# A change to a kernel

A Trainium2 kernel in Tile. Each change is traced through the code before it is run; then its result is given, and at the end why.

## The inputs

From the reference program:

~~~python
D_MODEL = 1024
BATCH = 1
SEQ = 1024
DEPTH = 1
DEC_BATCH = 1
DEC_SEQ = 64
PAST_LEN = 512
CHUNK = 64
Q_BLOCK = 128
NORM_EPS = 1e-6
SSM_D_INNER = 2 * D_MODEL
SSM_HEAD_DIM = 64
SSM_HEADS = SSM_D_INNER // SSM_HEAD_DIM
SSM_GROUPS = 4
SSM_HEADS_PER_GROUP = SSM_HEADS // SSM_GROUPS
SSM_D_STATE = 128
SSM_CONV = 4
SSM_CONV_DIM = SSM_D_INNER + 2 * SSM_GROUPS * SSM_D_STATE
DT_MIN = 1e-3
DT_MAX = 1e-1
ATT_HEADS = 8
ATT_HEAD_DIM = 64
ATT_QK_WIDTH = 2 * ATT_HEADS * ATT_HEAD_DIM
ATT_V_WIDTH = ATT_HEADS * 2 * ATT_HEAD_DIM
ROPE_THETA = 500000.0
ROT_DIM = ATT_HEAD_DIM // 4
D_FF = 2816
FFN_CONV = 3
IN_SIZES = (SSM_D_INNER, SSM_CONV_DIM, SSM_HEADS, ATT_QK_WIDTH, ATT_QK_WIDTH, ATT_V_WIDTH, D_MODEL, D_MODEL)
IN_WIDTH = sum(IN_SIZES)
kernel_name = "hybrid_ssd_diffattn_convffn_stream_step"
~~~

The reference program's inputs, by name, type and shape:

~~~text
x_prompt: float32 [1, 1024, 1024]
x_sample: float32 [1, 64, 1024]
cache_k: float32 [1, 1, 512, 16, 64]
cache_v: float32 [1, 1, 512, 8, 128]
state_ssm: float32 [1, 1, 32, 64, 128]
state_ssm_conv: float32 [1, 1, 3, 3072]
state_ffn_conv: float32 [1, 1, 2, 2816]
norm_mix_w: float32 [1, 1024]
w_in: float32 [1, 1024, 10272]
ssm_conv_w: float32 [1, 4, 3072]
ssm_conv_b: float32 [1, 3072]
ssm_dt_bias: float32 [1, 32]
ssm_a_log: float32 [1, 32]
ssm_d: float32 [1, 32]
ssm_norm_w: float32 [1, 2048]
q_norm_w: float32 [1, 64]
k_norm_w: float32 [1, 64]
lambda_q1: float32 [1, 64]
lambda_k1: float32 [1, 64]
lambda_q2: float32 [1, 64]
lambda_k2: float32 [1, 64]
subln_w: float32 [1, 128]
w_branch_ssm: float32 [1, 2048, 1024]
w_branch_attn: float32 [1, 1024, 1024]
w_out: float32 [1, 1024, 1024]
norm_ffn_w: float32 [1, 1024]
w_up: float32 [1, 1024, 5632]
ffn_conv_w: float32 [1, 3, 2816]
ffn_conv_b: float32 [1, 2816]
w_down: float32 [1, 2816, 1024]
~~~

## The kernel

This version passes the check below. Parts that the changes do not touch are left out, as marked.

~~~python
import math
from itertools import chain
from contextlib import ExitStack
import concourse.bass as bass
import concourse.tile as tile
from concourse import mybir
from concourse._compat import with_exitstack
F32 = mybir.dt.float32
R32 = mybir.dt.float32r
AF = mybir.ActivationFunctionType
ALU = mybir.AluOpType
AX = mybir.AxisListType
PSUM = bass.MemoryType.PSUM
DRAM = bass.MemoryType.DRAM
P = 128
D = 1024
KT = D // P
TP, TS = 1024, 64
T = TP + TS
PAST = 512
WIDE = ((0, 384), (384, 384), (768, 320))
EPS = 1e-6
LAMBDA_INIT = 0.8 - 0.6 * math.exp(0.0)
NEG = -1.0e30
DFF = 2816
FT = DFF // P
NORM = (128, 256, 192, 192, 192, 128)
LN_EXP = "natural_log_exp_and_others"
DOWN = (8, 6, 8)
QW = T // 4
ROWS = dict(fa=4, fb=4, fu=4, fs=2, fp=3, fh=2)
PARTS = ("b11", "t2", "b21", "t3", "t1", "t4", "b22")
FPADW = 2 + TP + 2 + TS
FCONVW = FPADW - 2
CONV_TILES = 24
B_Q, B_K, B_V, B_Z, B_X, B_G = 0, 8, 16, 20, 36, 60
WMAX = 4 * (256 + 16)
ATT_ORDER = (7, 0, 6, 1, 5, 2, 8, 4, 3)
BG = 8
TURNS = ((0, 1), (2,), (3,), (4,), (5,), (6, 7))
QR = 10
QSQ = 1
BF = 3
NXR = 4
NSQ = 3
QUICK = 400
AT = 4
AHEAD_IN = 100
AHEAD = 100
ZR = 3
LAST = 200
ATT_STEPS = 1.9
SCAN_STEPS = 1.5
BRANCH_AT = 4
def group(g):
    return 16 + g, 20 + g, *range(4 * g, 4 * g + 4)
ORDER = (("g", (15, 14)), ("z", range(4)), ("c", group(0)), ("g", range(13, 7, -1)), ("c", group(1)), ("c", group(2)),
         ("z", range(4, 8)), ("c", group(3)), ("z", range(8, 16)), ("g", range(7, 1, -1)))
O_MIX, O_FFN, O_CW, O_CB, O_SN, O_D = 0, 8, 16, 112, 136, 152
O_QN, O_KN, O_FW, O_FB, O_CS = 168, 176, 184, 250, 272
O_FS, O_DTB, O_AL, O_SUB, O_LAM = 344, 388, 420, 452, 580
N_PRM = 836
@with_exitstack
def hybrid_layer(ctx: ExitStack, tc: tile.TileContext, xT, prm, cst, rope, wvd, win, wbs, wba, wout, wup, wdn,
                 ckT, cv, st0, yT, kT, v, ssm, conv, ffn):
    nc = tc.nc
    V, S, G, PE = nc.vector, nc.scalar, nc.gpsimd, nc.tensor
    act = S.activation
    load = nc.sync.dma_start
    dram = ctx.enter_context(tc.tile_pool(name="dram", bufs=1, space=DRAM))
    cp = ctx.enter_context(tc.tile_pool(name="cp", bufs=1))
    def scratch(name, shape, dt=F32):
        return dram.tile(shape, dt, name=name, tag=name)
    q_st, k_st = (scratch(n, [2 * D, T]) for n in ("q_st", "k_st"))
    c_st = scratch("c_st", [2 * D, PAST])
    m_sc, n_sc = scratch("m_sc", [D, T]), scratch("n_sc", [D, T])
# ... lines 77 to 82 left out
    par = cp.tile([P, N_PRM], F32, name="par")
    con = cp.tile([P, 4 * P], F32, name="con")
    ident, ones, tri, blk = (con[:, i * P : (i + 1) * P] for i in range(4))
    eps_t = cp.tile([P, 1], F32, name="eps_t")
    V.memset(eps_t, EPS)
    def col(o):
        return par[:, o : o + 1]
    pm = ctx.enter_context(tc.tile_pool(name="pm", bufs=2, space=PSUM))
    more, at_bank = (None, 0), 0
    def acc(w):
        nonlocal at_bank
        pool, n = more
        at_bank = (at_bank + 1) % (n + 2)
        pool, tag = (pool, "mx") if at_bank < n else (pm, "mm")
        t = pool.tile([P, 512], F32, name=tag, tag=tag)
        return t[:, :w]
    wp = tc.alloc_tile_pool(name="wp", bufs=1, side="right")
    xn_pool = tc.alloc_tile_pool(name="xn", bufs=1, side="right")
    def rows_by_part(name):
        return [[xn_pool.tile([P, KT, w], R32, name=f"{name}_{u}{x}", tag=f"{u}{x}") for u in ("hi", "lo")]
                for x, (c, w) in enumerate(WIDE)]
    xn = rows_by_part("xn")
    extra, turn, ahead, quick = None, 0, AHEAD_IN, QUICK
    def weights(block, k, m, pool=None):
        nonlocal turn
        if pool is None:
            turn = (turn + 1) % 3
        p, b = (pool, 1) if pool is not None else (extra, 1) if extra is not None and turn == 0 else (wp, 2)
        w = p.tile([P, WMAX], F32, name="w_f", tag="w_f", bufs=b)
        hi = p.tile([P, WMAX], R32, name="w_hi", tag="w_hi", bufs=b)
        lo = p.tile([P, WMAX], R32, name="w_lo", tag="w_lo", bufs=b)
        w, hi, lo = (t[:, : k * m].rearrange("p (k m) -> p k m", k=k) for t in (w, hi, lo))
        with tc.high_priority(ahead):
            load(out=w, in_=block.rearrange("p (k m) -> p k m", k=k))
            S.copy(hi, w)
            V.tensor_tensor(out=lo, in0=w, in1=hi, op=ALU.subtract)
        return hi, lo
    def product(ps, terms):
        n = len(terms)
        for i, (a_hi, a_lo, b_hi, b_lo) in enumerate(terms):
            PE.matmul(ps, a_hi, b_hi, start=i == 0, stop=False)
            PE.matmul(ps, a_hi, b_lo, start=False, stop=False)
            PE.matmul(ps, a_lo, b_hi, start=False, stop=i == n - 1)
    def project(block, evac):
        w_hi, w_lo = weights(block, KT, P)
        for (c, w), (hi, lo) in zip(WIDE, xn):
            ps = acc(w)
            product(ps, [(w_hi[:, k], w_lo[:, k], hi[:, k], lo[:, k]) for k in range(KT)])
            with tc.high_priority(quick or ahead):
                evac(ps, c, w)
            yield
    def branch(stage, side, src, wts, gates, adds, out):
        parts = rows_by_part("b")
        for (c, w), (hi, lo) in zip(WIDE, parts):
            for k in range(8):
                if stage is None:
                    for u, t in enumerate((hi, lo)):
                        load(out=t[:, k].bitcast(F32), in_=src[D * u + P * k : D * u + P * (k + 1), c : c + w])
                else:
                    t = stage()[:, :w]
                    load(out=t, in_=src[P * k : P * (k + 1), c : c + w])
                    S.copy(hi[:, k], t)
                    V.tensor_tensor(out=lo[:, k], in0=t, in1=hi[:, k], op=ALU.subtract)
        for ms in TURNS:
            wt = [weights(wts[m], KT, P) for m in ms]
            for (c, w), (hi, lo) in zip(WIDE, parts):
                for m, (w_hi, w_lo) in zip(ms, wt):
                    beside = []
                    for d, r0 in ([(g_sc, gates)] if gates is not None else []) + [(d, 0) for d in adds]:
                        t = side()[:, :w]
                        load(out=t, in_=d[r0 + P * m : r0 + P * (m + 1), c : c + w])
                        beside.append(t)
                    to = beside[0] if beside else side()[:, :w]
                    ps = acc(w)
                    product(ps, [(w_hi[:, k], w_lo[:, k], hi[:, k], lo[:, k]) for k in range(KT)])
                    with tc.high_priority(ahead):
                        if not beside:
                            S.copy(to, ps)
                        elif not adds:
                            V.scalar_tensor_tensor(to, to, 1.0, ps, ALU.add, ALU.mult)
                        else:
                            V.tensor_tensor(out=beside[1], in0=beside[1], in1=ps, op=ALU.add)
                    if adds:
                        V.scalar_tensor_tensor(to, to, 1.0, beside[1], ALU.add, ALU.mult)
                        V.tensor_tensor(out=to, in0=to, in1=beside[2], op=ALU.add)
                    out(m, c, to)
                    yield
    def store(dst):
        return lambda m, c, t: load(out=dst[P * m : P * (m + 1), c : c + t.shape[1]], in_=t)
    def run(gen):
        for _ in gen:
            pass
    def rstd_of(pool, out, mean, w, tag, scale=1.0, top=384, t=None):
        t = t or [pool.tile([P, top], F32, name=f"{tag}{i}", tag=f"{tag}{i}") for i in range(2)]
        u, r = (x[: out.shape[0], :w] for x in t)
        act(u, mean, AF.Ln, bias=eps_t[: out.shape[0]], scale=scale)
        act(r, u, AF.Exp, scale=-0.5)
        act(u, r, AF.Square, scale=math.sqrt(0.5 * scale))
        V.scalar_tensor_tensor(u, mean, EPS / scale, u, ALU.add, ALU.mult)
        V.scalar_tensor_tensor(out, u, -1.5, r, ALU.add, ALU.mult)
    dq = tc.alloc_tile_pool(name="dq", bufs=1)
    nacum, decs = (dq.tile([P, 9, 32], F32, name=n) for n in ("nacum", "decs"))
    dtt = dq.tile([P, 2, 9, 32], F32, name="dtt")
    dt_tok, dtw = dtt[:, 0], dtt[:, 1]
    conv_o = dq.tile([P, CONV_TILES, 6], F32, name="conv_o")
    s1 = ExitStack()
    ps1 = s1.enter_context(tc.tile_pool(name="ps1", bufs=1, space=PSUM))
    more = s1.enter_context(tc.tile_pool(name="psx", bufs=3, space=PSUM)), 3
    def stat(w):
        t = ps1.tile([P, 512], F32, name="st", tag="st", bufs=3)
        return t[:, :w]
    st = tc.alloc_tile_pool(name="st", bufs=1, side="right")
    extra = tc.alloc_tile_pool(name="wx1", bufs=1, side="right")
    first = tc.alloc_tile_pool(name="wx0", bufs=1, side="right")
    with tc.tile_pool(name="nx", bufs=1) as nx:
        S.preload_act_table_set(LN_EXP)
        c = 0
        for x, w in enumerate(NORM):
            xc = nx.tile([P, KT, max(NORM)], F32, name="xc", tag="xc", bufs=3)
            ps = stat(w)
            for k in range(KT):
                load(out=xc[:, k, :w], in_=xT[:, k, c : c + w])
                if x == 0 and k == 3:
                    load(out=con, in_=cst)
            if x == 0:
                load(out=par, in_=prm)
                for a, b, by in ((O_MIX, O_CW, -1.0), (O_CW, O_SN, 0.5), (O_SN, O_D, -0.5), (O_QN, O_FW, -1.0)):
                    V.tensor_scalar_mul(par[:, a:b], par[:, a:b], by)
            for k in range(KT):
                sq = nx.tile([P, max(NORM)], F32, name="nsq", tag="nsq", bufs=NSQ)
                if k % 2:
                    (G if x else V).tensor_tensor(out=sq[:, :w], in0=xc[:, k, :w], in1=xc[:, k, :w], op=ALU.mult)
                else:
                    act(sq[:, :w], xc[:, k, :w], AF.Square)
                PE.matmul(ps, ones, sq[:, :w], start=k == 0, stop=k == KT - 1)
            rs = nx.tile([P, max(NORM)], F32, name="nrs", tag="nrs", bufs=2)
            rstd_of(nx, rs[:, :w], ps, w, "nn", 1.0 / D, max(NORM))
            for k in range(KT):
                xr = nx.tile([P, max(NORM)], F32, name="nxr", tag="nxr", bufs=NXR)
                (G if k % 3 == 2 else V).tensor_tensor(out=xr[:, :w], in0=xc[:, k, :w], in1=rs[:, :w], op=ALU.mult)
                hi, lo = (t[:, k, c % 384 : c % 384 + w] for t in xn[c // 384])
                act(hi, xr[:, :w], AF.Copy, scale=col(O_MIX + k))
                V.scalar_tensor_tensor(lo, xr[:, :w], col(O_MIX + k), hi, ALU.mult, ALU.subtract)
            c += w
    def staged(name):
        return st.tile([P, 384], F32, name=name, tag="zr", bufs=ZR)
    def values(f, dt=None, pools=(None, None)):
        m = 256 if dt is None else 272
        w2 = [weights(win[B_V + 2 * f - 4 + u] if dt is None else wvd[2 * f + u], 4, m, pools[u]) for u in range(2)]
        for i in range(9):
            n = min(P, T - i * P)
            ps = acc(m)[:n]
            hi, lo = (t[:, :, P * (i % 3) : P * (i % 3) + n] for t in xn[i // 3])
            product(ps, [(hi[:, k], lo[:, k],
                          w2[k // 4][0][:, k % 4], w2[k // 4][1][:, k % 4]) for k in range(KT)])
            vo = staged("vo")[:, :256]
            with tc.high_priority(quick or ahead):
                S.copy(vo[:n], ps[:, :256])
                if dt is not None:
                    V.tensor_tensor(out=dt[:n, i, 16 * f : 16 * f + 16], in0=ps[:, 256:],
                                    in1=par[:n, O_DTB + 16 * f : O_DTB + 16 * f + 16], op=ALU.add)
            load(out=v[P * i : P * i + n, 256 * f : 256 * (f + 1)], in_=vo[:n])
            yield
    V.memset(dtw[TS:, 8], 0.0)
    two = [values(0, dtw), values(1, dtw, (extra, first))]
    for _ in range(9):
        for u in two:
            next(u)
    quick = None
    first.release()
    with tc.tile_pool(name="qk", bufs=1) as qk:
        rp = qk.tile([P, 2, T], F32, name="rp")
        load(out=rp, in_=rope)
        wq8 = qk.tile([P, 8], F32, name="wq8")
        V.tensor_scalar_mul(wq8, par[:, O_QN : O_QN + 8], 0.125)
        def row(name, w=T):
            t = qk.tile([P, T], F32, name=name, tag="qr", bufs=QR)
            return t[:, :w]
        def split_out(src, j, n, to):
            hi = qk.tile([P, T], R32, name="qh", tag="qh", bufs=2)[:, :n]
            lo = qk.tile([P, T], R32, name="ql", tag="ql", bufs=2)[:, :n]
            S.copy(hi, src)
            V.tensor_tensor(out=lo, in0=src, in1=hi, op=ALU.subtract)
            for u, t in enumerate((hi, lo)):
                load(out=to[D * u + P * j : D * u + P * (j + 1), :], in_=t.bitcast(F32))
        def heads(blk0, wcol, to, plain):
            ss = row("ss")
            rows = [row("qr") for _ in range(KT)]
            def block(j):
                r = rows[j]
                def evac(ps, c, w):
                    S.copy(r[:, c : c + w], ps)
                    if j == 0:
                        act(ss[:, c : c + w], ps, AF.Square)
                    else:
                        sq = qk.tile([P, 384], F32, name="qsq", tag="qsq", bufs=QSQ)
                        act(sq[:, :w], ps, AF.Square)
                        V.tensor_tensor(out=ss[:, c : c + w], in0=ss[:, c : c + w], in1=sq[:, :w], op=ALU.add)
                return project(win[blk0 + j], evac)
            tiles = [block(j) for j in range(KT)]
            run(chain(*tiles))
            rs = qk.tile([P, T], F32, name="qrs", tag="qrs")
            for c, w in WIDE:
                ps = stat(w)
                PE.matmul(ps, blk, ss[:, c : c + w], start=True, stop=True)
                rstd_of(qk, rs[:, c : c + w], ps, w, "qn", 1.0 / 64)
            def finish(j):
                if plain is not None:
                    load(out=plain[P * j : P * (j + 1), :], in_=rows[j])
                split_out(rows[j], j, T, to)
            for j in range(2, KT):
                V.scalar_tensor_tensor(rows[j], rows[j], wcol(j), rs, ALU.mult, ALU.mult)
                finish(j)
            for j in range(2):
                V.scalar_tensor_tensor(rows[j], rows[j], wcol(j), rs, ALU.mult, ALU.mult)
            for c in (0, T // 2):
                cs = slice(c, c + T // 2)
                t1 = qk.tile([P, T // 2], F32, name="t1", tag="t1")
                t2 = qk.tile([P, T // 2], F32, name="t2", tag="t2")
                x1, x2, co, si = rows[0][:, cs], rows[1][:, cs], rp[:, 0, cs], rp[:, 1, cs]
                V.tensor_tensor(out=t1, in0=x2, in1=si, op=ALU.mult)
                V.tensor_tensor(out=t2, in0=x1, in1=si, op=ALU.mult)
                V.tensor_tensor(out=x1, in0=x1, in1=co, op=ALU.mult)
                V.tensor_tensor(out=x1, in0=x1, in1=t1, op=ALU.subtract)
                V.tensor_tensor(out=x2, in0=x2, in1=co, op=ALU.mult)
                V.tensor_tensor(out=x2, in0=x2, in1=t2, op=ALU.add)
            for j in range(2):
                finish(j)
        def steps():
            small = lambda n: qk.tile([P, 9, 32], F32, name=n, tag=n)
            da, e, t, t2 = (small(n) for n in ("da", "de", "dt", "dt2"))
            u = dtw
            act(e, u, AF.Abs)
            act(e, e, AF.Exp, scale=-1.0)
            V.tensor_scalar_add(t, e, 2.0)
            V.reciprocal(t, t)
            V.tensor_tensor(out=t, in0=t, in1=e, op=ALU.mult)
            V.tensor_tensor(out=t2, in0=t, in1=t, op=ALU.mult)
            V.tensor_scalar(e, t2, 1.0 / 17, None, ALU.mult)
            for n in (15, 13, 11, 9, 7, 5, 3):
                V.scalar_tensor_tensor(e, e, 1.0 / n, t2, ALU.add, ALU.mult)
            V.scalar_tensor_tensor(e, e, 1.0, t, ALU.add, ALU.mult)
            V.tensor_scalar_max(u, u, 0.0)
            V.scalar_tensor_tensor(dt_tok, e, 2.0, u, ALU.mult, ALU.add)
            an = qk.tile([P, 32], F32, name="an")
            act(an, par[:, O_AL : O_AL + 32], AF.Exp)
            V.scalar_tensor_tensor(da, dt_tok, -1.0, an.unsqueeze(1).to_broadcast([P, 9, 32]), ALU.mult, ALU.mult)
            V.memset(da[TS:, 8, :], 0.0)
            flat = lambda x: x.rearrange("p a b -> p (a b)")
            pa = stat(288)
            PE.matmul(pa, tri, flat(da), start=True, stop=True)
            V.tensor_scalar(flat(nacum), pa, -1.0, None, ALU.mult)
            pl = stat(288)
            PE.matmul(pl, ones, flat(da), start=True, stop=True)
            act(flat(decs), pl, AF.Exp)
            V.tensor_tensor(out=flat(dtw), in0=pl, in1=flat(nacum), op=ALU.add)
            act(dtw, dtw, AF.Exp)
            V.tensor_tensor(out=dtw, in0=dtw, in1=dt_tok, op=ALU.mult)
            af = row("af")[:32]
            for c, w in WIDE:
                pf = stat(512)
                for i in range(c // P, -(-(c + w) // P)):
                    n = min(P, T - i * P)
                    PE.matmul(pf[:32, i * P - c : i * P - c + n], da[:n, i], tri[:n, :n], start=True, stop=True)
                V.tensor_copy(af[:, c : c + w], pf[:32, :w])
            load(out=a_sc, in_=af)
        steps()
        heads(B_Q, lambda j: wq8[:, j : j + 1], q_st, None)
        run(values(2))
        run(values(3))
        for j in range(KT):
            ck = row("ck", PAST)
            load(out=ck, in_=ckT[P * j : P * (j + 1), :])
            split_out(ck, j, PAST, c_st)
        heads(B_K, lambda j: col(O_KN + j), k_st, kT)
    s1.close()
    more = None, 0
    ahead = AHEAD
    extra.release()
    extra = None
    cv_pool = tc.alloc_tile_pool(name="cv", bufs=1, side="right")
    seen = {}
    def gate_tiles(tiles):
        for j in tiles:
            def evac(ps, c, w):
                gt = staged("gt")[:, :w]
                seen["tanh"] = act(gt, ps, AF.Tanh, scale=0.5)
                load(out=g_sc[P * j : P * (j + 1), c : c + w], in_=gt)
            yield from project(win[B_G + j], evac)
    def z_tiles(tiles):
        for j in tiles:
            def evac(ps, c, w):
                zr = staged("zr")[:, :w]
                act(zr, ps, AF.Tanh, scale=0.5)
                V.scalar_tensor_tensor(zr, zr, 1.0, ps, ALU.add, ALU.mult)
                load(out=z_sc[P * j : P * (j + 1), c : c + w], in_=zr)
            yield from project(win[B_Z + j], evac)
    def conv_tiles(tiles):
        for f in tiles:
            tail = None
            def evac(ps, c, w):
                nonlocal tail
                n = min(w, TP - c)
                pre = cv_pool.tile([P, 387], F32, name="pre", tag="pre", bufs=2)
                cc = cv_pool.tile([P, 384], F32, name="cc", tag="cc", bufs=3)
                if tail is None:
                    G.memset(pre[:, 0:3], 0.0)
                else:
                    G.tensor_copy(pre[:, 0:3], tail)
                S.copy(pre[:, 3 : 3 + n], ps[:, :n])
                tail, m = pre[:, n : n + 3], w
                if n < w:
                    m = w + 3
                    G.tensor_copy(pre[:, n + 3 : n + 6], par[:, O_CS + 3 * f : O_CS + 3 * f + 3])
                    S.copy(pre[:, n + 6 : w + 6], ps[:, n:])
                    G.tensor_copy(conv_o[:, f, 0:3], tail)
                    G.tensor_copy(conv_o[:, f, 3:6], pre[:, w + 3 : w + 6])
                cw = lambda i: col(O_CW + 4 * f + i)
                act(cc[:, :m], pre[:, :m], AF.Identity, bias=col(O_CB + f), scale=cw(0))
                for i in range(1, 4):
                    V.scalar_tensor_tensor(cc[:, :m], pre[:, i : i + m], cw(i), cc[:, :m], ALU.mult, ALU.add)
                act(pre[:, :m], cc[:, :m], AF.Tanh)
                V.scalar_tensor_tensor(cc[:, :m], pre[:, :m], 1.0, cc[:, :m], ALU.add, ALU.mult)
                load(out=x_sc[P * f : P * (f + 1), c : c + n], in_=cc[:, :n])
                if n < w:
                    load(out=x_sc[P * f : P * (f + 1), c + n : c + w], in_=cc[:, n + 3 : m])
            yield from project(win[B_X + f], evac)
    def stream():
        for kind, which in ORDER:
            yield from {"c": conv_tiles, "z": z_tiles, "g": gate_tiles}[kind](which)
        two = [gate_tiles([j]) for j in (1, 0)]
        for _ in WIDE:
            for u in two:
                yield next(u)
    filler, spare = stream(), 0.0
    def fill(rate):
        nonlocal spare
        spare += rate
        while spare >= 1:
            next(filler, None)
            spare -= 1
    with (tc.tile_pool(name="ak", bufs=1) as ak, tc.tile_pool(name="at", bufs=1) as at,
          tc.tile_pool(name="psc", bufs=1, space=PSUM) as psc, tc.tile_pool(name="psa", bufs=1, space=PSUM) as pa):
        def head_tiles(h):
            def fetch(name, n, b, parts):
                t = ak.tile([P, n], R32, name=name, tag=name, bufs=b)
                for lo, src in parts:
                    load(out=t[lo : lo + src.shape[0]].bitcast(F32), in_=src)
                return t
# ... lines 432 to 438 left out
            v_t = ak.tile([P, 9, P], F32, name="v_t", tag="v_t", bufs=2)
            load(out=v_t[:, :8], in_=v[0:TP, P * h : P * (h + 1)].rearrange("(a p) e -> p a e", p=P))
            load(out=v_t[:TS, 8], in_=v[TP:T, P * h : P * (h + 1)])
            cv_t = ak.tile([P, 4, P], F32, name="cv_t", tag="cv_t", bufs=1)
            load(out=cv_t, in_=cv[:, P * h : P * (h + 1)].rearrange("(a p) e -> p a e", p=P))
            return q_t, kh_t, kl_t, ch_t, cl_t, v_t, cv_t
        def attend(h, i, tiles, o_t, ssq, s0):
# ... lines 446 to 448 left out
            sm = at.tile([P, 2], F32, name="sm", tag="sm", bufs=3)
            mx = at.tile([P, 2], F32, name="mx", tag="mx", bufs=3)
            both = None
            sc = []
            for c in range(2):
                if nk <= 512:
                    if both is None:
                        both = psc.tile([P, 1024], F32, name="sc", tag="sc", bufs=2)
                    ps = both[:, 512 * c : 512 * c + 512]
                else:
                    ps = psc.tile([P, 1024], F32, name="sc", tag="sc", bufs=2)
# ... lines 460 to 480 left out
            for c in range(2):
                p_t = at.tile([P, 1024], F32, name="p_t", tag="p_t", bufs=4)
# ... lines 483 to 491 left out
            for b0 in range(0, nb, 4):
                pt = pa.tile([P, 512], F32, name="pt", tag="pt", bufs=2)
                a4 = at.tile([P, 512], F32, name="a_t", tag="a_t", bufs=AT)
# ... lines 495 to 508 left out
            po = pa.tile([P, 512], F32, name="po", tag="pt", bufs=2)
# ... lines 510 to 521 left out
        def head_out(h, o_t, ssq, s0):
            ms, rs, t0, t1 = (at.tile([P, 9], F32, name=n, tag=n, bufs=2) for n in ("ms", "ors", "on0", "on1"))
# ... lines 524 to 532 left out
            for b0 in range(0, 9, 4):
                pt = pa.tile([P, 512], F32, name="pt2", tag="pt", bufs=2)
# ... lines 535 to 540 left out
                hi, lo = (at.tile([P, 512], R32, name=n, tag="a_t", bufs=AT)[:, :w] for n in ("oh", "ol"))
# ... lines 542 to 545 left out
        tiles = head_tiles(0)
        lam = at.tile([P, 4], F32, name="lam")
        lt = at.tile([P, 512], F32, name="lt", tag="a_t", bufs=AT)[:, :64]
        wsub = at.tile([P, P], F32, name="wsub")
# ... lines 550 to 555 left out
        nlam = at.tile([P, 1], F32, name="nlam")
        V.tensor_tensor(out=nlam, in0=lam[:, 1:2], in1=lam[:, 0:1], op=ALU.subtract)
        V.tensor_scalar_add(nlam, nlam, -LAMBDA_INIT)
        late = []
        for h in range(8):
            if h:
                tiles = head_tiles(h)
            o_t = at.tile([P, 9, P], F32, name="o_t", tag="o_t", bufs=2)
            ssq = at.tile([P, 9], F32, name="ssq", tag="ssq", bufs=2)
            s0 = at.tile([P, 9], F32, name="s0", tag="s0", bufs=2)
# ... lines 566 to 581 left out
    with (tc.tile_pool(name="sin", bufs=1) as sin, tc.tile_pool(name="sp", bufs=1) as sp,
          tc.tile_pool(name="psi", bufs=1, space=PSUM) as psi, tc.tile_pool(name="pss", bufs=1, space=PSUM) as pss):
        more = psi, 1
        def fetch(g, c, w):
            t = sin.tile([P, 6, 384], F32, name="in", tag="in", bufs=2)
            z = sin.tile([P, 4, 384], F32, name="zin", tag="zin", bufs=2)[:, :, :w]
            four = slice(4 * P * g, 4 * P * (g + 1))
            for u in range(2):
                load(out=t[:, u, :w], in_=x_sc[P * (16 + 4 * u + g) : P * (17 + 4 * u + g), c : c + w])
            for d, src in ((t[:, 2:, :w], x_sc), (z, z_sc)):
                load(out=d, in_=src[four, c : c + w].rearrange("(j p) t -> p j t", p=P))
            return t[:, 0:2], t[:, 2:6], z
        def front(g, ch, o, bx, xs):
            L = P if ch < 8 else TS
            c0, cs = P * ch, slice(o, o + L)
            h8 = slice(8 * g, 8 * g + 8)
            bc = sin.tile([P, 8, P], F32, name="bc", tag="bc", bufs=4)
            load(out=bc[:, :, :L], in_=a_sc[h8, c0 : c0 + L].unsqueeze(0).to_broadcast([P, 8, L]))
            e2 = sp.tile([P, 4, P], F32, name="e2", tag="e2", bufs=3)
# ... lines 601 to 603 left out
            tr = psi.tile([P, 512], F32, name="tr", tag="tr")
            for j in range(4):
                PE.transpose(tr[:L, P * j : P * (j + 1)], xs[:, j, cs], ident)
            cb = psi.tile([P, 512], F32, name="cb", tag="cb")
            PE.transpose(cb[:L, 0:P], bx[:, 0, cs], ident)
            PE.matmul(cb[:L, P : P + L], bx[:, 0, cs], bx[:, 1, cs], start=True, stop=True)
            b_cb = sp.tile([P, 2 * P], F32, name="b_cb", tag="b_cb", bufs=3)
            S.copy(b_cb[:L, : P + L], cb[:L, : P + L])
            xx = sp.tile([P, 2, 8, 64], F32, name="xx", tag="xx", bufs=2)
# ... lines 613 to 620 left out
        def back(g, ch, bx, y, state, start, L, cs, bc, e2, b_cb, xdt, xw):
            h8 = slice(8 * g, 8 * g + 8)
            yi = psi.tile([P, 4, P], F32, name="yi", tag="yi")
# ... lines 624 to 628 left out
            if state is not None:
                ye = pss.tile([P, 4, P], F32, name="ye", tag="ye")
# ... lines 631 to 636 left out
            up = pss.tile([P, 512], F32, name="stp", tag="stp")
            PE.matmul(up, b_cb[:L, :P], xw[:L].rearrange("p e q -> p (e q)"), start=True, stop=True)
            new = sp.tile([P, 512], F32, name="state", tag="state", bufs=2)
# ... lines 640 to 648 left out
        def gated(g, c, w, xs, zt, y):
            for j in range(4):
                V.scalar_tensor_tensor(y[:, j], xs[:, j, :w], col(O_D + 4 * g + j), y[:, j], ALU.mult, ALU.add)
            G.tensor_tensor(out=y, in0=y, in1=zt, op=ALU.mult)
            act(zt, y, AF.Square)
            G.tensor_tensor(out=zt[:, 0:2], in0=zt[:, 0:2], in1=zt[:, 2:4], op=ALU.add)
            G.tensor_tensor(out=zt[:, 0], in0=zt[:, 0], in1=zt[:, 1], op=ALU.add)
        def normed(g, c, w, xs, zt, y):
            rows = slice(4 * P * g, 4 * P * (g + 1))
            part = lambda d: d[rows, c : c + w].rearrange("(j p) t -> p j t", p=P)
            ps = psi.tile([P, 512], F32, name="gst", tag="cb")[:, :w]
            PE.matmul(ps, ones, zt[:, 0], start=True, stop=True)
            rs = sp.tile([P, 384], F32, name="grs", tag="grs", bufs=2)[:, :w]
            with tc.high_priority(ahead):
                S.copy(rs, ps)
            rstd_of(sp, rs, rs, w, "gn", 0.25 / 512)
            for j in range(4):
                V.scalar_tensor_tensor(y[:, j], y[:, j], col(O_SN + 4 * g + j), rs, ALU.mult, ALU.mult)
            load(out=part(y_sc), in_=y)
        def scan():
# ... lines 669 to 671 left out
            def begin(i, g, c, w, o):
                return front(g, (c + o) // P, o, *got[i][:2])
            coming = begin(*steps[0])
            for n, (i, g, c, w, o) in enumerate(steps):
                now, coming = coming, begin(*steps[n + 1]) if n + 1 < len(steps) else None
                if c == 0 and o == 0:
                    state = None
                    start = sp.tile([P, 512], F32, name="start", tag="start")
# ... lines 680 to 682 left out
                if o == 0:
                    y = sp.tile([P, 4, 384], F32, name="y", tag="y", bufs=2)
# ... lines 685 to 699 left out
        def stage():
            return bs.tile([P, 384], F32, name="b_f", tag="b_f", bufs=BF)
        def side():
            return bs.tile([P, 384], F32, name="b_g", tag="b_g", bufs=BG)
        def branch_tiles():
            nonlocal bs
            with tc.issue_after(seen["tanh"].ins):
                S.preload_act_table_set(LN_EXP)
            cv_pool.release()
            st.release()
            bs = tc.alloc_tile_pool(name="bs", bufs=1, side="right")
            yield from branch(None, side, o_sc, wba, D, (), store(m_sc))
            yield from branch(stage, side, y_sc[:D], wbs[0], None, (), store(n_sc))
# ... lines 713 to 717 left out
        load(out=conv, in_=conv_o)
# ... lines 719 to 721 left out
    units = tc.alloc_tile_pool(name="un", bufs=1)
    def unit(pool, tag):
        return pool.tile([P, 4, QW], R32, name=tag, tag=tag)
    mix = [[[unit(units, f"m{q}{h}{x}") for x in range(2)] for h in range(2)] for q in range(4)]
    def mixed(m, c, t):
        w = t.shape[1]
        for q in range(c // QW, -(-(c + w) // QW)):
            a, b = max(c, QW * q), min(c + w, QW * (q + 1))
            hi, lo = (u[:, m % 4, a - QW * q : b - QW * q] for u in mix[q][m // 4])
            S.copy(hi, t[:, a - c : b - c])
            V.tensor_tensor(out=lo, in0=t[:, a - c : b - c], in1=hi, op=ALU.subtract)
# ... lines 733 to 735 left out
    beyond = tc.alloc_tile_pool(name="un2", bufs=1, side="right")
    rows = tc.alloc_tile_pool(name="rw", bufs=1)
    psf = ctx.enter_context(tc.tile_pool(name="psf", bufs=1, space=PSUM))
    more = ctx.enter_context(tc.tile_pool(name="psm", bufs=5, space=PSUM)), 5
# ... lines 740 to 743 left out
    def row(tag, name, dt=F32):
        w = {"fa": 4 * QW, "fb": 4 * QW + 8, "fp": 2 * QW + 4}.get(tag, 2 * QW)
        return rows.tile([P, w], dt, name=name, tag=tag, bufs=ROWS[tag])
    def couple(t, n=2):
        return t[:, : n * QW].rearrange("p (a t) -> p a t", a=n)
    def split(hi, lo, src):
        S.copy(hi, src)
        V.tensor_tensor(out=lo, in0=src, in1=hi, op=ALU.subtract)
    x1 = [[] for _ in range(4)]
    sums = [None] * 4
    B = {}
    kept = {}
    def kept_weights(block, at):
        w = wp.tile([P, WMAX], F32, name="w_f", tag="w_f", bufs=2)[:, :1024]
        hi, lo = (unit(*u).rearrange("p a t -> p (a t)")[:, :1024] for u in home[at])
        with tc.high_priority(ahead):
            load(out=w, in_=block)
            split(hi, lo, w)
        return hi, lo
# ... lines 763 to 789 left out
    def norm(q):
        ps = psf.tile([P, 512], F32, name="st2", tag="st2")[:, :QW]
        for i, s in enumerate(sums[q]):
            PE.matmul(ps, ones, s, start=i == 0, stop=i == 1)
        t = [row("fu", "n2") for _ in range(2)]
        rs = t[1][:, :QW]
        rstd_of(rows, rs, ps, QW, "n2", 1.0 / D, t=t)
        yield
        for k in range(KT):
            x = x1[q][k // 4][:, k % 4]
            V.scalar_tensor_tensor(x, x, col(O_FFN + k), rs, ALU.mult, ALU.mult)
    def part(name, s, *src):
        hi, lo = B[name, s] = [unit(*at) for at in home[name, s]]
        n = 4 // len(src)
        for j, t in enumerate(src):
            js = slice(n * j, n * (j + 1))
            split(hi[:, js], lo[:, js], t)
# ... lines 807 to 809 left out
        V.tensor_tensor(out=b11, in0=b12, in1=b11, op=ALU.subtract)
# ... lines 811 to 813 left out
        V.tensor_tensor(out=b12, in0=b22, in1=b12, op=ALU.subtract)
# ... lines 815 to 820 left out
    def left_parts(f, early=None):
        a = []
        for r in range(2):
            w = wp.tile([P, WMAX], F32, name="w_f", tag="w_f", bufs=2)
# ... lines 825 to 828 left out
        G.tensor_tensor(out=s1, in0=q21, in1=q22, op=ALU.add)
        G.tensor_tensor(out=s2, in0=s1, in1=q11, op=ALU.subtract)
        def own(src):
            t = row("fa", "wh", R32)
            hi, lo = t[:, :512], t[:, 544:1056]
            split(hi, lo, src)
            return hi, lo
# ... lines 836 to 843 left out
        G.tensor_tensor(out=q21, in0=q11, in1=q21, op=ALU.subtract)
        yield 3, own(q21)
        t = [wp.tile([P, WMAX], R32, name=n, tag=n, bufs=2) for n in ("w_hi", "w_lo")]
# ... lines 847 to 850 left out
        G.tensor_tensor(out=s2, in0=q12, in1=s2, op=ALU.subtract)
        hi, lo = (wp.tile([P, WMAX], R32, name=n, tag=n, bufs=2)[:, :512] for n in ("w_hi", "w_lo"))
        split(hi, lo, s2)
        yield 6, (hi, lo)
    def first_half():
        for q in range(2):
            yield from norm(q)
            yield
            part("b11", q, x1[q][0])
            yield
            part("b21", q, x1[q][1])
            yield
# ... lines 863 to 867 left out
        for _ in range(2):
# ... lines 869 to 887 left out
    def hidden_row(r):
        name, s = PARTS[r % 14 // 2], r % 2
        hi, lo = (unit(*at) for at in home[name, s])
        t = couple(row("fb", "hr"), 4)
        load(out=t, in_=h_sc[P * r : P * (r + 1), :].rearrange("p (a t) -> p a t", a=4))
        split(hi, lo, t)
        return [u.rearrange("p a t -> p (a t)") for u in (hi, lo)]
# ... lines 895 to 902 left out
        def pile(key, p, s, start):
            if start:
                banks[key, s] = acc(QW)
            ps, w, b = banks[key, s], left[f][p], B[PARTS[p], s]
            for k in range(4):
                c = slice(P * k, P * (k + 1))
                for i, (x, y) in enumerate(((0, 0), (0, 1), (1, 0))):
                    PE.matmul(ps, w[x][:, c], b[y][:, k], start=start and k == i == 0, stop=k == 3 and i == 2,
                              skip_group_check=not start)
            return ps
        def gate(h):
            n = 544 + 2 * h
            cc = both[:, 548 * h : 548 * h + 548]
            cw = lambda i: col(O_FW + 3 * f + i)
            act(cc[:, :n], pre[h][:, :n], AF.Identity, bias=col(O_FB + f), scale=cw(0))
            for i in range(1, 3):
                V.scalar_tensor_tensor(cc[:, :n], pre[h][:, i : i + n], cw(i), cc[:, :n], ALU.mult, ALU.add)
            act(cc[:, :n], cc[:, :n], AF.Silu)
            return cc
        def put(h, cc):
            for o, d, n in ((0, 0, 544),) if h == 0 else ((0, 0, 480), (480, 482, 64)):
                G.tensor_tensor(out=hb[h][:, o : o + n], in0=hb[h][:, o : o + n], in1=cc[:, d : d + n], op=ALU.mult)
            load(out=h_sc[P * f : P * (f + 1), 544 * h : 544 * (h + 1)], in_=hb[h][:, :544])
        at = yield
        for _ in range(14):
# ... lines 928 to 955 left out
    def begun(f):
        u = pair(f)
        next(u)
        return u
    def more_left(f):
        x = next(coming, None)
        if x is not None:
            left.setdefault(f, {})[x[0]] = x[1]
# ... lines 964 to 970 left out
    for _ in range(2):
# ... lines 972 to 989 left out
    load(out=ffn, in_=ffn_o)
    k0, path = 0, (x1_sc, x2_sc, x3_sc, yT)
    for g, n in enumerate(DOWN):
        while len(hid) < min(FT, k0 + n):
            hid.append(hidden_row(len(hid)))
        for m in range(KT):
# ... lines 996 to 998 left out
            load(out=x, in_=path[g][P * m : P * (m + 1), :])
            for c, w in WIDE:
                ps = acc(w)
                product(ps, [(w_hi[:, i], w_lo[:, i], *(u[:, c : c + w] for u in hid[k0 + i])) for i in range(n)])
                V.tensor_tensor(out=x[:, c : c + w], in0=x[:, c : c + w], in1=ps, op=ALU.add)
                if g == 2 and m == KT - 1:
                    load(out=yT[P * m :, c : c + w], in_=x[:, c : c + w])
            if g < 2 or m < KT - 1:
                load(out=path[g + 1][P * m : P * (m + 1), :], in_=x)
            if g < 2 and len(hid) < FT and (g == 0 and len(hid) < 14 or g == 1):
                hid.append(hidden_row(len(hid)))
        k0 += n
    rows.release()
    beyond.release()
    units.release()
    wp.release()
def pack(inputs):
    import numpy as np
    A = {k: np.asarray(a) for k, a in inputs.items()}
    def blocks(w, m=P):
        k, n = w.shape
        return np.ascontiguousarray(w.reshape(k // P, P, n // m, m).transpose(2, 1, 0, 3).reshape(n // m, P, -1))
    def rows(v):
        return v.reshape(-1, P).T
    w = A["w_in"][0]
    cut = np.cumsum([0, 2048, 3072, 32, 1024, 1024, 1024, 1024, 1024])
    z, xbc, dt, q, k, v, gs, ga = (w[:, a:b] for a, b in zip(cut[:-1], cut[1:]))
    by_dim = lambda x: x.reshape(D, 16, 64).transpose(0, 2, 1).reshape(D, D)
    vb = v.reshape(2, 4, P, 4, 256).transpose(3, 0, 2, 1, 4)
    db = dt.reshape(2, 4, P, 2, 16).transpose(3, 0, 2, 1, 4)
    wvd = np.concatenate([vb[:2], db], 4).reshape(4, P, -1)
    vb = vb[2:].reshape(4, P, 1024)
    win = np.concatenate([blocks(by_dim(q)), blocks(by_dim(k)), vb, blocks(z), blocks(xbc), blocks(gs), blocks(ga)])
    wd = A["w_down"][0]
    parts, k0 = [], 0
    for n in DOWN:
        s = wd[P * k0 : P * (k0 + n)].reshape(n, P, 8, P).transpose(1, 2, 0, 3)
        parts.append(s.reshape(P, -1))
        k0 += n
    x = np.concatenate([A["x_prompt"][0], A["x_sample"][0]], 0)
    rep = lambda a: np.broadcast_to(a.reshape(1, -1), (P, a.size))
    hd = lambda a: np.repeat(a.reshape(8, 8).T, 16, axis=0)
    prm = np.concatenate([
        rows(A["norm_mix_w"][0]), rows(A["norm_ffn_w"][0]),
        A["ssm_conv_w"][0].reshape(4, 24, P).transpose(2, 1, 0).reshape(P, 96), rows(A["ssm_conv_b"][0]),
        rows(A["ssm_norm_w"][0]), rows(np.repeat(A["ssm_d"][0], 64)),
        hd(A["q_norm_w"][0]), hd(A["k_norm_w"][0]),
        A["ffn_conv_w"][0].reshape(3, FT, P).transpose(2, 1, 0).reshape(P, 3 * FT), rows(A["ffn_conv_b"][0]),
        A["state_ssm_conv"][0, 0].reshape(3, 24, P).transpose(2, 1, 0).reshape(P, 72),
        A["state_ffn_conv"][0, 0].reshape(2, FT, P).transpose(2, 1, 0).reshape(P, 2 * FT),
        rep(A["ssm_dt_bias"][0]), rep(A["ssm_a_log"][0]), rep(A["subln_w"][0]),
        rep(A["lambda_q1"][0]), rep(A["lambda_k1"][0]), rep(A["lambda_q2"][0]), rep(A["lambda_k2"][0]),
    ], 1)
    i = np.arange(P)
    cst = np.concatenate([np.eye(P), np.ones((P, P)), i[:, None] <= i[None, :], (i[:, None] % 16) == (i[None, :] % 16)], 1)
    pos = np.concatenate([np.arange(TP), PAST + np.arange(TS)]).astype(np.float32)
    freq = np.power(np.float32(500000.0), -np.arange(8, dtype=np.float32) * np.float32(2.0) / np.float32(16))
    ang = (pos[None, :] * freq[:, None].astype(np.float32)).astype(np.float64)
    tab = lambda f: np.repeat(f(ang), 16, axis=0)
    rope = np.stack([tab(np.cos), tab(np.sin)], 1)
    f = lambda a: np.ascontiguousarray(a, dtype=np.float32)
    return {
        "xT": f(x.T.reshape(KT, P, T).transpose(1, 0, 2)), "prm": f(prm), "cst": f(cst), "rope": f(rope),
        "wvd": f(wvd), "win": f(win), "wbs": f(blocks(A["w_branch_ssm"][0]).reshape(8, P, 2, 1024).transpose(2, 0, 1, 3)),
        "wba": f(blocks(A["w_branch_attn"][0])), "wout": f(blocks(A["w_out"][0])), "wup": f(blocks(A["w_up"][0])),
        "wdn": f(np.concatenate(parts, 1)),
        "ckT": f(A["cache_k"][0, 0].transpose(2, 1, 0).reshape(D, PAST)),
        "cv": f(A["cache_v"][0, 0].reshape(PAST, D)),
        "st0": f(A["state_ssm"][0, 0].transpose(2, 0, 1).reshape(P, 2 * D)),
    }
_OUTS = [((D, T), "float32"), ((D, T), "float32"), ((T, D), "float32"), ((2, P, 2 * D), "float32"),
         ((P, CONV_TILES, 6), "float32"), ((P, FT, 4), "float32")]
def unpack(got):
    import numpy as np
    yT, kT, v, ssm, conv, ffn = got
    c = np.ascontiguousarray
    y = yT.T
    k = kT.reshape(64, 16, T).transpose(2, 1, 0)
    vv = v.reshape(T, 8, P)
    st = ssm.reshape(2, P, 32, 64).transpose(0, 2, 3, 1)
    cn = conv.transpose(2, 1, 0).reshape(2, 3, 3072)
    fn = ffn.transpose(2, 1, 0).reshape(2, 2, DFF)
    return (c(y[None, :TP]), c(y[None, TP:]),
            c(k[None, None, :TP]), c(vv[None, None, :TP]), c(st[0][None, None]), c(cn[0][None, None]), c(fn[0][None, None]),
            c(k[None, None, TP:]), c(vv[None, None, TP:]), c(st[1][None, None]), c(cn[1][None, None]), c(fn[1][None, None]))
def kernel(**inputs):
    import numpy as _np
    import concourse.bacc as _bacc
    import concourse.tile as _tile
    from concourse import mybir as _mybir
    from concourse.bass_utils import run_bass_kernel_spmd as _run
    nc = _bacc.Bacc("TRN2", target_bir_lowering=False, num_devices=1)
    arrays, args = {}, []
    for name, a in pack(inputs).items():
        arrays[f"in_{name}_dram"] = a
        args.append(nc.dram_tensor(f"in_{name}_dram", a.shape, _mybir.dt.from_np(a.dtype), kind="ExternalInput").ap())
    for i, (shape, dtype) in enumerate(_OUTS):
        dt = _mybir.dt.from_np(_np.dtype(dtype))
        args.append(nc.dram_tensor(f"out_{i}_dram", shape, dt, kind="ExternalOutput").ap())
    with _tile.TileContext(nc, schedule_with_timeline_sim=True) as tc:
        hybrid_layer(tc, *args)
    r = _run(nc, [arrays], core_ids=[0])
    return unpack([r.results[0][f"out_{i}_dram"] for i in range(len(_OUTS))])
~~~

## The check

Each version is built for the chip and then run in the instruction-level simulator with its race detector on. The run must end, and the outputs must be finite and agree with the reference within bounds. A version can fail by a data race, a semaphore race, a deadlock, NaN or inf, wrong values, a read of memory that it has not written, or a refusal by the build. The simulator fills memory that was never written with NaN and refuses most reads of bytes that still belong to an earlier tile. Tile gives a tile its slot at its first write; tiles of one tag take their slots in the order in which the code first writes them, while other ready work may be reordered; a deadlock over slots is found when the kernel is built. The race detector takes semaphore waits and drains, with what follows from them, as order. Queue order serves between TensorE's matmuls and transposes, except in the row-tile case below; on another engine it does not order a compute instruction's write after an earlier compute instruction's read, whatever the distance. It also counts as data races, when nothing orders them, two engines on one PSUM bank and 32-partition quadrant, reads included; two matmuls from different row tiles of one tiling mode into one bank and quadrant; and two Pool instructions in which different Q7 cores both read or both write the same 16 partitions, the cores being counted from each operand's start partition. A wait on an engine's compute instruction covers its earlier compute instructions. Most reads of SBUF or PSUM bytes last written under another tensor's name are refused, padding included.

## Change 1, to the kernel above

~~~diff
--- before.py
+++ after.py
@@ -41,8 +41,8 @@
 QR = 10
 QSQ = 1
 BF = 3
-NXR = 4
-NSQ = 3
+XR = 5
+ROOTS = ((0, 1), (1, 3), (3, 6), (6, 9))
 QUICK = 400
 AT = 4
 AHEAD_IN = 100
@@ -61,7 +61,7 @@
 O_FS, O_DTB, O_AL, O_SUB, O_LAM = 344, 388, 420, 452, 580
 N_PRM = 836
 @with_exitstack
-def hybrid_layer(ctx: ExitStack, tc: tile.TileContext, xT, prm, cst, rope, wvd, win, wbs, wba, wout, wup, wdn,
+def hybrid_layer(ctx: ExitStack, tc: tile.TileContext, xT, xt, prm, cst, rope, wvd, win, wbs, wba, wout, wup, wdn,
                  ckT, cv, st0, yT, kT, v, ssm, conv, ffn):
     nc = tc.nc
     V, S, G, PE = nc.vector, nc.scalar, nc.gpsimd, nc.tensor
@@ -194,36 +194,33 @@
     st = tc.alloc_tile_pool(name="st", bufs=1, side="right")
     extra = tc.alloc_tile_pool(name="wx1", bufs=1, side="right")
     first = tc.alloc_tile_pool(name="wx0", bufs=1, side="right")
-    with tc.tile_pool(name="nx", bufs=1) as nx:
-        S.preload_act_table_set(LN_EXP)
+    rtok = dq.tile([P, 9], F32, name="rtok")
+    nx = tc.alloc_tile_pool(name="nx", bufs=1)
+    S.preload_act_table_set(LN_EXP)
+    load(out=par[:, :O_CW], in_=prm[:, :O_CW])
+    V.tensor_scalar_mul(par[:, :O_CW], par[:, :O_CW], -1.0)
+    def plain_rows():
         c = 0
         for x, w in enumerate(NORM):
             xc = nx.tile([P, KT, max(NORM)], F32, name="xc", tag="xc", bufs=3)
-            ps = stat(w)
             for k in range(KT):
                 load(out=xc[:, k, :w], in_=xT[:, k, c : c + w])
-                if x == 0 and k == 3:
-                    load(out=con, in_=cst)
-            if x == 0:
-                load(out=par, in_=prm)
-                for a, b, by in ((O_MIX, O_CW, -1.0), (O_CW, O_SN, 0.5), (O_SN, O_D, -0.5), (O_QN, O_FW, -1.0)):
-                    V.tensor_scalar_mul(par[:, a:b], par[:, a:b], by)
             for k in range(KT):
-                sq = nx.tile([P, max(NORM)], F32, name="nsq", tag="nsq", bufs=NSQ)
-                if k % 2:
-                    (G if x else V).tensor_tensor(out=sq[:, :w], in0=xc[:, k, :w], in1=xc[:, k, :w], op=ALU.mult)
-                else:
-                    act(sq[:, :w], xc[:, k, :w], AF.Square)
-                PE.matmul(ps, ones, sq[:, :w], start=k == 0, stop=k == KT - 1)
-            rs = nx.tile([P, max(NORM)], F32, name="nrs", tag="nrs", bufs=2)
-            rstd_of(nx, rs[:, :w], ps, w, "nn", 1.0 / D, max(NORM))
-            for k in range(KT):
-                xr = nx.tile([P, max(NORM)], F32, name="nxr", tag="nxr", bufs=NXR)
-                (G if k % 3 == 2 else V).tensor_tensor(out=xr[:, :w], in0=xc[:, k, :w], in1=rs[:, :w], op=ALU.mult)
                 hi, lo = (t[:, k, c % 384 : c % 384 + w] for t in xn[c // 384])
-                act(hi, xr[:, :w], AF.Copy, scale=col(O_MIX + k))
-                V.scalar_tensor_tensor(lo, xr[:, :w], col(O_MIX + k), hi, ALU.mult, ALU.subtract)
+                act(hi, xc[:, k, :w], AF.Copy, scale=col(O_MIX + k))
+                V.scalar_tensor_tensor(lo, xc[:, k, :w], col(O_MIX + k), hi, ALU.mult, ALU.subtract)
             c += w
+            yield
+    def token_roots():
+        V.memset(rtok, 1.0)
+        for a, b in ROOTS:
+            for i in range(a, b):
+                n = min(P, T - i * P)
+                t = nx.tile([P, D], F32, name="xt", tag="xt", bufs=3)
+                load(out=t[:n], in_=xt[P * i : P * i + n, :])
+                act(t[:n], t[:n], AF.Square, accum_out=rtok[:n, i : i + 1])
+            rstd_of(nx, rtok[:, a:b], rtok[:, a:b], b - a, "nt", 1.0 / D, 9)
+            yield
     def staged(name):
         return st.tile([P, 384], F32, name=name, tag="zr", bufs=ZR)
     def values(f, dt=None, pools=(None, None)):
@@ -237,19 +234,38 @@
                           w2[k // 4][0][:, k % 4], w2[k // 4][1][:, k % 4]) for k in range(KT)])
             vo = staged("vo")[:, :256]
             with tc.high_priority(quick or ahead):
-                S.copy(vo[:n], ps[:, :256])
-                if dt is not None:
-                    V.tensor_tensor(out=dt[:n, i, 16 * f : 16 * f + 16], in0=ps[:, 256:],
-                                    in1=par[:n, O_DTB + 16 * f : O_DTB + 16 * f + 16], op=ALU.add)
+                if dt is None:
+                    S.copy(vo[:n], ps[:, :256])
+                else:
+                    act(vo[:n], ps[:, :256], AF.Copy, scale=rtok[:n, i : i + 1])
+                    V.scalar_tensor_tensor(dt[:n, i, 16 * f : 16 * f + 16], ps[:, 256:], rtok[:n, i : i + 1],
+                                           par[:n, O_DTB + 16 * f : O_DTB + 16 * f + 16], ALU.mult, ALU.add)
             load(out=v[P * i : P * i + n, 256 * f : 256 * (f + 1)], in_=vo[:n])
             yield
     V.memset(dtw[TS:, 8], 0.0)
     two = [values(0, dtw), values(1, dtw, (extra, first))]
-    for _ in range(9):
-        for u in two:
-            next(u)
+    more_rows, roots = plain_rows(), token_roots()
+    next(more_rows)
+    for i in range(9):
+        if i == 0:
+            next(two[0])
+            next(more_rows)
+            next(roots)
+            load(out=par[:, O_CW:], in_=prm[:, O_CW:])
+            for a, b, by in ((O_CW, O_SN, 0.5), (O_SN, O_D, -0.5), (O_QN, O_FW, -1.0)):
+                V.tensor_scalar_mul(par[:, a:b], par[:, a:b], by)
+            next(two[1])
+            run(more_rows)
+            load(out=con, in_=cst)
+            run(roots)
+        else:
+            for u in two:
+                next(u)
     quick = None
+    nx.release()
     first.release()
+    extra.release()
+    extra = None
     with tc.tile_pool(name="qk", bufs=1) as qk:
         rp = qk.tile([P, 2, T], F32, name="rp")
         load(out=rp, in_=rope)
@@ -258,6 +274,25 @@
         def row(name, w=T):
             t = qk.tile([P, T], F32, name=name, tag="qr", bufs=QR)
             return t[:, :w]
+        rrow = qk.tile([P, T], F32, name="rrow")
+        for c, w in WIDE:
+            ps = stat(512)
+            for i in range(c // P, -(-(c + w) // P)):
+                n = min(P, T - i * P)
+                dg = qk.tile([P, P], F32, name="dg", tag="dg", bufs=2)
+                V.tensor_scalar_mul(dg[:n, :n], ident[:n, :n], rtok[:n, i : i + 1])
+                PE.matmul(ps[:, i * P - c : i * P - c + n], ones[:n, :], dg[:n, :n], start=True, stop=True)
+            S.copy(rrow[:, c : c + w], ps[:, :w])
+        def rooted_rows():
+            parts = rows_by_part("xn")
+            for (c, w), (hi, lo) in zip(WIDE, parts):
+                for k in range(KT):
+                    x = qk.tile([P, 384], F32, name="xr", tag="xr", bufs=XR)[:, :w]
+                    load(out=x, in_=xT[:, k, c : c + w])
+                    V.tensor_tensor(out=x, in0=x, in1=rrow[:, c : c + w], op=ALU.mult)
+                    act(hi[:, k], x, AF.Copy, scale=col(O_MIX + k))
+                    V.scalar_tensor_tensor(lo[:, k], x, col(O_MIX + k), hi[:, k], ALU.mult, ALU.subtract)
+            return parts
         def split_out(src, j, n, to):
             hi = qk.tile([P, T], R32, name="qh", tag="qh", bufs=2)[:, :n]
             lo = qk.tile([P, T], R32, name="ql", tag="ql", bufs=2)[:, :n]
@@ -265,7 +300,7 @@
             V.tensor_tensor(out=lo, in0=src, in1=hi, op=ALU.subtract)
             for u, t in enumerate((hi, lo)):
                 load(out=to[D * u + P * j : D * u + P * (j + 1), :], in_=t.bitcast(F32))
-        def heads(blk0, wcol, to, plain):
+        def heads(blk0, wcol, to, plain, root=None):
             ss = row("ss")
             rows = [row("qr") for _ in range(KT)]
             def block(j):
@@ -280,12 +315,24 @@
                         V.tensor_tensor(out=ss[:, c : c + w], in0=ss[:, c : c + w], in1=sq[:, :w], op=ALU.add)
                 return project(win[blk0 + j], evac)
             tiles = [block(j) for j in range(KT)]
-            run(chain(*tiles))
+            run(chain(*tiles[: KT - 2]))
+            for _ in WIDE:
+                for u in tiles[KT - 2 :]:
+                    next(u)
+            yield
             rs = qk.tile([P, T], F32, name="qrs", tag="qrs")
             for c, w in WIDE:
-                ps = stat(w)
+                ps, to_rs = stat(w), rs[:, c : c + w]
                 PE.matmul(ps, blk, ss[:, c : c + w], start=True, stop=True)
-                rstd_of(qk, rs[:, c : c + w], ps, w, "qn", 1.0 / 64)
+                if root is None:
+                    rstd_of(qk, to_rs, ps, w, "qn", 1.0 / 64)
+                else:
+                    r = root[:, c : c + w]
+                    ms = ss[:, c : c + w]
+                    V.tensor_tensor(out=ms, in0=r, in1=ps, op=ALU.mult)
+                    V.tensor_tensor(out=ms, in0=ms, in1=r, op=ALU.mult)
+                    rstd_of(qk, to_rs, ms, w, "qn", 1.0 / 64)
+                    V.tensor_tensor(out=to_rs, in0=to_rs, in1=r, op=ALU.mult)
             def finish(j):
                 if plain is not None:
                     load(out=plain[P * j : P * (j + 1), :], in_=rows[j])
@@ -308,6 +355,7 @@
                 V.tensor_tensor(out=x2, in0=x2, in1=t2, op=ALU.add)
             for j in range(2):
                 finish(j)
+            yield
         def steps():
             small = lambda n: qk.tile([P, 9, 32], F32, name=n, tag=n)
             da, e, t, t2 = (small(n) for n in ("da", "de", "dt", "dt2"))
@@ -347,19 +395,20 @@
                 V.tensor_copy(af[:, c : c + w], pf[:32, :w])
             load(out=a_sc, in_=af)
         steps()
-        heads(B_Q, lambda j: wq8[:, j : j + 1], q_st, None)
+        q_heads = heads(B_Q, lambda j: wq8[:, j : j + 1], q_st, None, rrow)
+        next(q_heads)
+        xn = rooted_rows()
+        run(q_heads)
         run(values(2))
         run(values(3))
         for j in range(KT):
             ck = row("ck", PAST)
             load(out=ck, in_=ckT[P * j : P * (j + 1), :])
             split_out(ck, j, PAST, c_st)
-        heads(B_K, lambda j: col(O_KN + j), k_st, kT)
+        run(heads(B_K, lambda j: col(O_KN + j), k_st, kT))
     s1.close()
     more = None, 0
     ahead = AHEAD
-    extra.release()
-    extra = None
     cv_pool = tc.alloc_tile_pool(name="cv", bufs=1, side="right")
     seen = {}
     def gate_tiles(tiles):
@@ -1058,7 +1107,7 @@
     rope = np.stack([tab(np.cos), tab(np.sin)], 1)
     f = lambda a: np.ascontiguousarray(a, dtype=np.float32)
     return {
-        "xT": f(x.T.reshape(KT, P, T).transpose(1, 0, 2)), "prm": f(prm), "cst": f(cst), "rope": f(rope),
+        "xT": f(x.T.reshape(KT, P, T).transpose(1, 0, 2)), "xt": f(x), "prm": f(prm), "cst": f(cst), "rope": f(rope),
         "wvd": f(wvd), "win": f(win), "wbs": f(blocks(A["w_branch_ssm"][0]).reshape(8, P, 2, 1024).transpose(2, 0, 1, 3)),
         "wba": f(blocks(A["w_branch_attn"][0])), "wout": f(blocks(A["w_out"][0])), "wup": f(blocks(A["w_up"][0])),
         "wdn": f(np.concatenate(parts, 1)),
~~~

### Trace

1. The hunks, in order.
- Constants: `NXR`, `NSQ` go; `XR = 5` and `ROOTS` come.
- Signature and `pack`: a new DRAM input `xt` [1088, 1024], in the same position in both (after `xT`).
- Norm block: `rtok` [P, 9] in pool `dq`; `nx` becomes a manually released pool; `par` is loaded in two parts, split at `O_CW` = 16; generators `plain_rows` (tag `xc`, writes `xn`) and `token_roots` (tag `xt`, writes `rtok`).
- `values`: evacuation scales by `rtok[:n, i : i + 1]` when `dt` is given.
- Driver loop: interleaves the four generators, moves the `con` load, and releases `nx` and `extra` after it.
- `qk`: `rrow`, `dg`, `rooted_rows` (tag `xr`, new `xn` tiles).
- `heads`: becomes a generator with `root`; its last two blocks are interleaved.
- Tail: `extra.release()` moved up.

2. Arguments. `args` follows the dictionary order of `pack`: xT, xt, prm, cst. The signature reads `xT, xt, prm, cst`. They agree. `par[:, :O_CW]` takes columns 0 to 15, scaled by -1. The remaining ranges (16,136) by 0.5, (136,152) by -0.5 and (168,184) by -1 equal the old ones. No column is scaled twice.

3. `plain_rows`, first trip: x = 0, w = 128, c = 0. Eight loads fill `xc[:, k, :128]`; `act(hi, ..., scale=col(O_MIX + k))` reads columns 0 to 7 of `par`, which the first partial load wrote. The last trip starts at 128+256+192+192+192 = 960, part 2, offset 192, width 128, ending at 320. The widths fit `WIDE`. `xn` is then x times -w, without the root.

4. Driver order, run by hand. `more_rows, roots = plain_rows(), token_roots()` only creates generators; no body line runs. `next(more_rows)` traces the first row block. At i = 0 the first line is `next(two[0])`. Does that body stop before it touches the root?
- `values(0, dtw)` gets its weights, then at i = 0 has n = 128, `ps = acc(272)`, and the product over `xn[0]` columns 0 to 127, which are written.
- It then takes `dt is not None` and traces `act(vo[:n], ps[:, :256], AF.Copy, scale=rtok[:n, i : i + 1])`, then `V.scalar_tensor_tensor(dt[...], ps[:, 256:], rtok[:n, i : i + 1], par[:n, O_DTB + 16 * f : ...], ALU.mult, ALU.add)`, then the store to `v`. Only after that comes its single `yield`.

So `rtok[:128, 0:1]` is read inside the first `next(two[0])`.

5. Who writes `rtok` earlier? Its writers are `V.memset(rtok, 1.0)`, the `accum_out=rtok[...]` and the `rstd_of` in `token_roots`. All three stand inside the generator. It first advances at `next(roots)`, two statements after `next(two[0])`. No line outside the generator writes it. Dependencies come from the recorded access history, so the later memset becomes a write after this read, not its producer. The high-priority block cannot reverse that. The suspicion stays open and leads to a failure: the `act` reads a `[128,1]` scale that nothing has written.

6. The same trip for `par`. The operand for f = 0 is columns 388 to 403. Only `load(out=par[:, :O_CW], in_=prm[:, :O_CW])` has been traced. `load(out=par[:, O_CW:], ...)` follows after `next(roots)`. The bias is therefore also read before its bytes exist. This is a second, independent read of unwritten columns, in a tile that already has a slot. `values(1, ...)` starts after both writers, so it and the trips i = 1 to 8 find defined values.

7. The root itself. `ROOTS` covers 0 to 8 once. The last tile has n = 64, and the memset gives the other rows 1.0. In `rstd_of`, `out` and `mean` are the same slice; `mean` is last read into `u`, before the final line writes `out`. The result is minus the reciprocal root, and minus w times minus root restores the sign. This closes.

8. `rrow`. For c = 768 the trips i = 6, 7, 8 write 128, 128 and 64 columns, ending at 320 = w. `ident` and `ones` come from `load(out=con, in_=cst)`, traced before `qk` opens. `ones[:n, :]` against `dg[:n, :n]` gives [128, n] in one bank. The following `S.copy` reads only `:w`. Closed.

9. `heads` with `root`. Six blocks run in sequence; then blocks 6 and 7 alternate over three parts, with two live weight sets against `bufs=2` in `wp`. With `extra` now None, none comes from the released pool. `ms = r * ps * r` takes one PSUM input; the second product takes none. Signs: the raw row carries minus w, `r` is negative, `rs` and `wcol` are both negative, so q is right.

10. `xn = rooted_rows()` requests new tiles under tags of one slot. The last readers of the old ones are the q blocks, all traced before `next(q_heads)` returns. Later `values(2)` and the K heads see the rebound name. No old tile is read after a new one is written, so no slot cycle arises here.

11. Space in `qk`, in bytes. Fixed: cp 5424, dq 5184, wp 26112, xn 69632, st 4608, together 110960. Old qk is 8704+32+43520+17408+1536+4352+3072+4352+4608+128 = 87712. The old total with `extra` 13056 is 211728. The new one drops 13056 and adds rrow 4352, dg 1024, xr 7680 = 13056, plus rtok padded to 64: 211792, against about 208 KiB = 212992, apart from lines 77 to 82, left out. That fits. Releases go `first`, then `extra` on the right, and `nx` alone on top of the left.

12. Weighing. The arithmetic, slots and space hold. The fault met first is in the first trip of `values(0)`: `rtok` is read before its memset is traced, then `par[:, 388:404]` before its load. Both follow from the generator order, on every schedule. The build might object to a tile read before it has a slot, or NaN might be what is reported, but the nature of the fault is a read of unwritten memory. The forecast is that the check stops on that read.

Verdict before the run: it reads memory that it has not written, or goes out of bounds (chance of passing: 4 in 100).

### Result

The version read memory that it had not written, or went out of bounds.

~~~text
RuntimeError: Attempt to read data for sbuf tensor rtok_116 (id: 19) accessed memory that's uninitialized
~~~

## Trying a fix

Steps 4 to 6 found this fault: `rtok_116` is the `rtok` read as a scale in the first `next(two[0])`. A repair must trace both `next(roots)` and the `par[:, O_CW:]` load before it; the driver is the one place that serves both operands.

~~~diff
--- before.py
+++ after.py
@@ -249,10 +249,10 @@
     for i in range(9):
         if i == 0:
-            next(two[0])
-            next(more_rows)
             next(roots)
             load(out=par[:, O_CW:], in_=prm[:, O_CW:])
             for a, b, by in ((O_CW, O_SN, 0.5), (O_SN, O_D, -0.5), (O_QN, O_FW, -1.0)):
                 V.tensor_scalar_mul(par[:, a:b], par[:, a:b], by)
+            next(two[0])
+            next(more_rows)
             next(two[1])
             run(more_rows)
~~~

The first root step fills `rtok` column 0, which is all that trip 0 of `values(0)` and `values(1)` reads; `run(roots)` precedes trip 1, and the bias columns are loaded and scaled before use. No tile or byte is added, so the space total stays. What remains is a fault in `rrow`, `rooted_rows` or the signs that the early stop hid, or a slot cycle from the new order; both look unlikely. Chance of passing: 86 in 100.

The patched version passed the check.

The run confirms that root column 0 and the bias columns are there in time, and that the rest of the change holds in the simulator; the patched version was not run on a chip. One clause of the try is wrong: the bias columns, 388 to 419, are only loaded, since the scaled ranges end at column 183. Nor is the driver the only place for the repair, since the load of those columns can stand elsewhere. The patch cures the fault by the order of the trace alone. It gives up tracing the first product ahead of the first root and puts the whole 820-column load before it; loading only the bias columns beside the `par[:, :O_CW]` load would have been enough for them.

## Why change 1 failed

Tile's dependencies follow the traced accesses, so a memset or load traced after a read is a write after that read and not its source; a Python generator writes nothing until it is advanced. Before the change the norm block loaded all of `par` and put the root into `xn` before `values` was started.

A chip would be harmed, though this was not run there: by the code, the first 128 tokens of `v` columns 0 to 255 would be scaled by leftover bytes, and those of `dtw` columns 0 to 15 scaled and biased by them.

The trace in hindsight. Steps 4 to 6 decided it, and they hold. One slip is found, in step 11: it pads `eps_t` and `rtok` to a multiple of 32 bytes but counts `par` at 3344, which pads to 3360. Its sums are therefore 211744 and 211808 bytes, still under 212992, apart from the left-out lines 77 to 82 that it names. In step 9, `rs` is negative only as `rstd_of` writes it; the product with `r` that follows makes it positive before the rows are multiplied by it.

The result settles the doubt in step 12: the build let the read through, and the simulator reported uninitialized memory, not NaN. Step 6's second fault was not reached by the message; in the failing code it follows from the order of statements. The patched version does not have it, because its load of `par[:, O_CW:]` covers columns 388 to 403 and comes before `next(two[0])`.

To carry over. When writes move into a Python generator, list which lines each `next` really traces, and check that the writes which give the bytes their wanted values are traced before any statement that traces a read of them; an earlier memset alone would only quiet the report of uninitialized memory for those bytes, not give right values. Check the same for each column range of a load that was split.
